# A change to a kernel

A Trainium2 kernel in raw Bass. Each change is traced through the code before it is run; then its result is given, and at the end why.

## The inputs

From the reference program:

~~~python
D_MODEL = 1024
BATCH = 1
SEQ = 256
DEPTH = 2
CHUNK = 64
N_MIXERS = 2
N_SSD_LAYERS = (DEPTH + 1) // 2
N_ATTN_LAYERS = DEPTH // 2
EPS = 1e-6
SSD_EXPAND = 2
SSD_D_INNER = SSD_EXPAND * D_MODEL
SSD_HEAD_DIM = 64
SSD_HEADS = SSD_D_INNER // SSD_HEAD_DIM
SSD_GROUPS = 4
SSD_HEADS_PER_GROUP = SSD_HEADS // SSD_GROUPS
SSD_STATE = 128
SSD_CONV = 4
SSD_CONV_CH = SSD_D_INNER + 2 * SSD_GROUPS * SSD_STATE
SSD_IN = SSD_D_INNER + SSD_CONV_CH + SSD_HEADS
ATTN_HEADS = 8
ATTN_HEAD_DIM = D_MODEL // ATTN_HEADS // 2
ATTN_V_DIM = 2 * ATTN_HEAD_DIM
ATTN_IN = 3 * D_MODEL
ROPE_THETA = 500000.0
ROPE_DIM = ATTN_HEAD_DIM // 4
Q_BLOCK = 128
D_FF = 2816
FFN_CONV = 3
N_A = DEPTH // 2
N_B = DEPTH - N_A
MEM_LEN = 256
MEM_HEADS = 4
MEM_HEAD_DIM = D_MODEL // 8
MEM_WIDTH = MEM_HEADS * MEM_HEAD_DIM
CONV_DIM = D_MODEL
CONV_WIDTH = 3
FOX_HEADS = 8
FOX_HEAD_DIM = D_MODEL // FOX_HEADS
FOX_WIDTH = FOX_HEADS * FOX_HEAD_DIM
D_FF_2 = ((8 * D_MODEL // 3 + 255) // 256) * 256
def setup_inputs(seed=0):
    out = dict(first_inputs(seed))
    for name, value in second_inputs(seed + 1).items():
        if name != "x":
            out[name + "_2"] = value
    return out
def setup_inputs(seed=0):
    import zlib
    import numpy as np
    out = dict(_drawn_inputs(seed))
    spreads = {}
    factors = {'ssd_conv_b': 2.775,
     'attn_q_norm_g': 2.885,
     'attn_k_norm_g': 2.957,
     'attn_lk1': 3.189,
     'attn_lk2': 5.004,
     'attn_subln_g': 3.048,
     'ffn_conv_b': 3.653,
     'ffn_norm_2': 4.304,
     'mix_norm_2': 2.909,
     'mem_norm_2': 8.0,
     'kv_norm_2': 8.0,
     'final_norm_2': 2.731}
    for name, (base, spread) in spreads.items():
        noise = np.random.default_rng([zlib.crc32(name.encode()), seed]).standard_normal(out[name].shape)
        drawn = base * np.exp(spread * noise) if base else spread * noise
        out[name] = __import__('jax').numpy.asarray(drawn.astype(out[name].dtype))
    for name, factor in factors.items():
        out[name] = (out[name] * factor).astype(out[name].dtype)
    return out
~~~

## The kernel

This version passes the check below. Parts that the changes do not touch are left out, as marked.

~~~python
import math
from contextlib import ExitStack, contextmanager
import numpy as np
import concourse.bass as bass
from concourse import mybir
F32 = mybir.dt.float32
F32R = mybir.dt.float32r
I32 = mybir.dt.int32
ACT = mybir.ActivationFunctionType
ALU = mybir.AluOpType
AX_X = mybir.AxisListType.X
P = 128
T = 256
TH = T // P
D = 1024
DK = D // P
EPS = 1e-6
RING = 3
# ... lines 19 to 37 left out
SSD_INNER, SSD_GROUPS, SSD_STATE, SSD_HEADS, SSD_HD, SSD_TAPS = 2048, 4, 128, 32, 64, 4
# ... lines 39 to 43 left out
SSD_XBC = SSD_INNER + 2 * SSD_GROUPS * SSD_STATE
FF = 2816
FT = FF // P
FU = FT // 2
ATT_HEADS, ATT_HD = 8, 64
# ... lines 49 to 55 left out
VALUE_COLUMNS = (10, 12, 14)
# ... lines 57 to 59 left out
        self.sem, self.n, self.step, self.loop, self.per = sem, start, step, None, 0
    def value(self, ahead=0):
        v = (self.n + ahead) * self.step
        return v if self.loop is None else v + self.loop * (self.per * self.step)
    def plus(self):
        self.n += 1
        return self.step
    def next(self, n=1):
        self.n += n
        return self.value()
# ... lines 70 to 74 left out
        self.eng, self.sem, self.all = eng, sem, {}
# ... lines 76 to 145 left out
def build_program(nc, A, out):
    with ExitStack() as ctx:
# ... lines 148 to 161 left out
        h_hi, h_lo = h[:, :, 0, :], h[:, :, 1, :]
        proj = sb("proj", [P, 40, T])
# ... lines 164 to 171 left out
        ones = sb("ones", [P, P])
        upper = sb("upper", [P, P])
# ... lines 174 to 181 left out
        log_f = cols[:, 16:32].rearrange("p (a h) -> p a h", a=TH)
# ... lines 183 to 185 left out
        S = sb("scratch", [P, 7168])
# ... lines 187 to 195 left out
        ps = ctx.enter_context(nc.psum_tensor("ps", [P, 8, 512], F32))
        STAT, FFN_STAT = 7, 3
# ... lines 198 to 228 left out
        v_last = proj[:, 8:16, :].rearrange("p (a k) t -> p a (k t)", a=TH)
# ... lines 230 to 255 left out
        def bank(b, n=2):
# ... lines 257 to 266 left out
        def vcol(name, i):
            return vec[:, bass.ds(COL[name] + i, 1)]
# ... lines 269 to 418 left out
        def _(pool):
# ... lines 420 to 430 left out
            for m, v in ((ones, 1.0), (upper, 1.0), (half_ones, 0.0),
# ... lines 432 to 441 left out
            select(upper[:], [[1, P]], 0, -1, 0.0, ALU.is_ge)
# ... lines 443 to 451 left out
        def _(pe):
# ... lines 453 to 460 left out
            cum_f_done = c("cum_f_done")
# ... lines 462 to 468 left out
            h_ready = c("h_ready")
# ... lines 470 to 474 left out
            log_f_ready = c("log_f_ready")
# ... lines 476 to 492 left out
            small_done = c("small_done")
            small_normed = c("small_normed")
            small_turned = c("small_turned")
            final_x = c("final_x")
# ... lines 497 to 502 stand in the diff
            x_taken = c("x_taken")
            state_read = c("state_read")
            y_off_ready = c("y_off_ready")
            state_ready = c("state_ready")
            su_done = c("su_done")
            sums_ready = c("sums_ready")
            turned = c("turned")
            x_staged = c("x_staged", step=16)
            y_done = c("y_done")
            y_read = c("y_read", -2)
# ... lines 513 to 519 stand in the diff
                        pe.wait_ge(lo_split.sem, lo_split.next())
                    if b is not None and reused:
                        pe.wait_ge(evacuated.sem, evacuated.value(-1))
                    evacuated.n += 1
                wh = w_hi[:, s, :].rearrange("p (k n) -> p k n", k=DK)
                wl = w_lo[:, s, :].rearrange("p (k n) -> p k n", k=DK)
                for k in ks:
                    if first:
                        pe.wait_ge(h_ready.sem, h_ready.next())
                    for a in range(2):
                        o = ps[:, 4 + s if b is None else b, a * T:(a + 1) * T]
                        if by_token:
                            tok = slice(a * P, (a + 1) * P)
                            mm(o, h_hi[:, k, tok], wh[:, k, :], start=(k == 0 and a == 0), stop=False,
                               skip_group_check=True)
# ... lines 535 to 540 stand in the diff
                        mm(o, hi, h_lo[:, k, :], start=False, stop=False, skip_group_check=True)
                        last = mm(o, lo, h_hi[:, k, :], start=False, stop=(k == DK - 1), skip_group_check=True)
                if ks[-1] == DK - 1:
                    last.then_inc(su_done.sem, su_done.plus())
                    slot[0] = (s + 1) % RING
            def wide_unit(b, first=False, ks=range(DK), reused=False):
                s = slot[0]
                if ks[0] == 0:
                    pe.wait_ge(lo_split.sem, lo_split.next())
                    if reused:
# ... lines 551 to 554 left out
                for k in ks:
                    if first:
                        pe.wait_ge(h_ready.sem, h_ready.next())
                    for a in range(2):
                        mm(ps[:, b + a, :], wh[:, k, a * P:(a + 1) * P], h[:, k, :, :].rearrange("p c t -> p (c t)"),
                           start=(k == 0), stop=False, skip_group_check=True)
                        last = mm(ps[:, b + a, 0:T], wl[:, k, a * P:(a + 1) * P], h_hi[:, k, :],
                                  start=False, stop=(k == DK - 1), skip_group_check=True)
                if ks[-1] == DK - 1:
                    last.then_inc(su_done.sem, su_done.plus())
                    slot[0] = (s + 1) % RING
            def woven(n, bank_of=lambda j: None):
                def step(t):
                    if t < 2 * n:
                        up_unit(ks=range(t % 2 * DK // 2, (t % 2 + 1) * DK // 2), b=bank_of(t // 2))
# ... lines 570 to 591 left out
            def norm_sum(squares_sum=partial, b=STAT, columns=False):
                pe.wait_ge(sums_ready.sem, sums_ready.next())
                if columns:
                    for a in range(TH):
                        mm(ps[:, b, T + a:T + a + 1], squares_sum[:, a * P:(a + 1) * P], ones[:, 0:1],
                           start=True, stop=True)
                mm(ps[:, b, 0:T], ones[:], squares_sum, start=True,
                   stop=True).then_inc(stat_done.sem, stat_done.plus())
            def more_ups(n):
                trips = n // RING if n >= 2 * RING else 0
                if trips:
                    with c.repeat(trips, {lo_split: RING, evacuated: RING, su_done: RING}):
                        for _ in range(RING):
                            up_unit()
                for _ in range(n - RING * trips):
                    up_unit()
            def second_up(squares_sum=partial, b=None, columns=False):
                up_unit(ks=range(DK // 2), b=b, reused=False)
                norm_sum(squares_sum, columns=columns)
                up_unit(ks=range(DK // 2, DK), b=b)
            def ups(n):
                up_unit(first=True)
                second_up()
                more_ups(n - 2)
            def downs(n):
                down_unit(first=True)
                trips = (n - 2) // RING if n >= 2 + 2 * RING else 0
                if trips:
                    with c.repeat(trips, {lo_split: RING, hid_ready: RING, su_done: RING}):
                        for _ in range(RING):
                            down_unit()
# ... lines 623 to 629 stand in the diff
                    norm_sum(b=FFN_STAT)
                    wide_unit(6, ks=range(DK // 2, DK))
                else:
                    turn_small(FOX_HEADS, FFN_STAT)
                    wide_unit(6)
                wide_unit(0)
                wide_unit(6, reused=True)
                pe.wait_ge(evacuated.sem, evacuated.value(-1))
                down_unit(first=True)
                with c.repeat(FU - 4, {lo_split: 3, evacuated: 2, su_done: 3, hid_ready: 1}):
                    wide_unit(4, reused=True)
                    wide_unit(6, reused=True)
                    down_unit()
                for _ in range(2):
                    wide_unit(4, reused=True)
# ... lines 645 to 650 stand in the diff
                    for a in range(2):
                        pe.wait_ge(evacuated.sem, evacuated.value(-3))
                        up_unit(b=b + a, reused=False)
                up_unit(first=True, b=4, reused=False)
                up_unit(ks=range(DK // 2), b=5, reused=False)
                norm_sum(b=FFN_STAT)
                up_unit(ks=range(DK // 2, DK), b=5)
                up_unit(b=6, reused=False)
                up_unit(b=7, reused=False)
# ... lines 660 to 679 left out
            def small_product(n):
                pe.wait_ge(small_ready.sem, small_ready.next())
                o = ps[0:n, STAT, 0:T]
                for k in range(DK):
                    mm(o, small_hi[:, k, 0:n], h_hi[:, k, :], start=(k == 0), stop=False)
                    mm(o, small_hi[:, k, 0:n], h_lo[:, k, :], start=False, stop=False)
                    last = mm(o, small_lo[:, k, 0:n], h_hi[:, k, :], start=False, stop=(k == DK - 1))
                last.then_inc(small_done.sem, small_done.plus())
            def turn_small(n, b=STAT, total=small_sum):
# ... lines 689 to 702 left out
            def decay_sums():
                pe.wait_ge(dA_ready.sem, dA_ready.next())
                mm(ps[:, STAT, 0:64], upper[:], dA, start=True, stop=True)
                mm(ps[:, STAT, 64:96], ones[:], dA[:, 0:32], start=True, stop=True)
                for a in range(TH):
                    last = mm(ps[0:SSD_HEADS, STAT, T + a * P:T + (a + 1) * P], dA[:, 32 * a:32 * a + 32], upper[:],
# ... lines 709 to 882 left out
            up_unit()
# ... lines 884 to 886 left out
            up_unit(ks=range(DK // 2))
            pe.wait_ge(cb_read.sem, cb_read.next())
            new_state(0, 1)
            up_unit(ks=range(DK // 2, DK))
            state_out(0, 1)
            up_unit(b=3, reused=False)
# ... lines 893 to 900 left out
            up_unit(first=True)
# ... lines 902 to 904 left out
            for n in range(2, 12):
                up_unit(by_token=(n >= 8))
# ... lines 907 to 914 left out
            up_unit(first=True)
            def o_sum(i):
                pe.wait_ge(o_squares.sem, o_squares.next())
                mm(ps[:, 6, :], ones[:], flat(o_sq[i]), start=True, stop=True).then_inc(o_summed.sem, o_summed.plus())
            def diff_step(t):
                part = sum(KV_PARTS[:t])
                for k in range(part, part + KV_PARTS[t]):
                    up_unit(ks=range(k % DK, k % DK + 1), b=4 + k // DK % 2, by_token=((k // DK + 1) % 4 >= 2))
# ... lines 923 to 937 left out
            ffn()
# ... lines 939 to 943 left out
            down_unit()
            more_ups(4)
            for j in range(4):
                down_unit(last=(j == 3))
# ... lines 948 to 965 stand in the diff
            up_unit(b=JOINT_UP_BANKS[2], reused=False)
            pe.wait_ge(evacuated.sem, evacuated.value(-1))
            def query_parts(t):
                part = sum(JOINT_UPS[:t])
                for k in range(part, part + JOINT_UPS[t]):
                    up_unit(ks=range(k % DK, k % DK + 1), b=JOINT_UP_BANKS[3 + k // DK])
# ... lines 972 to 988 left out
            ffn()
# ... lines 990 to 994 left out
            for a in range(TH):
                last = mm(ps[:, STAT, a:a + 1], partial[:, a * P:(a + 1) * P], ones[:, 0:1], start=True, stop=True)
            last.then_inc(stat_done.sem, stat_done.plus())
        @block.scalar
        def _(act):
# ... lines 1000 to 1021 left out
            h_hi_made = c("h_hi_made")
# ... lines 1023 to 1027 left out
            small_done = c("small_done")
# ... lines 1029 to 1058 left out
            small_landed = c("small_landed", step=16)
            source_ready = c("source_ready")
            sp_exp = c("sp_exp")
            sp_in = c("sp_in")
# ... lines 1063 to 1068 stand in the diff
            step = c("act_step")
            su_done = c("su_done")
            trig_in = c("trig_in")
            turned = c("turned")
# ... lines 1073 to 1076 left out
            def split_part(part):
# ... lines 1078 to 1080 left out
                ins = f(w_hi[:, s, half], raw[:, s, half], ACT.Copy)
# ... lines 1082 to 1085 left out
            def split(s):
                act.wait_ge(landed[s].sem, landed[s].next())
                f(w_hi[:, s, :], raw[:, s, :], ACT.Copy).then_inc(hi_split.sem, hi_split.plus())
            def split_next(trips=1):
                if unit[0] + RING < UNITS:
                    split(slot[0])
                unit[0] += trips
                slot[0] = (slot[0] + 1) % RING
# ... lines 1094 to 1096 left out
            def one_unit(work=lambda j, s: None, j=0, late=lambda j, s: None):
                act.wait_ge(su_done.sem, su_done.next())
                s = slot[0]
                work(j, s)
                split_next()
                late(j, s)
            def units(n, work=lambda j, s: None, j0=0, late=lambda j, s: None, **extra):
                trips = n // RING if n >= 2 * RING else 0
                if trips:
                    with c.repeat(trips, per_trip(**{k: RING * v for k, v in extra.items()})) as i:
                        for j in range(RING):
                            act.wait_ge(su_done.sem, su_done.next())
                            s = slot[0]
                            work(i * RING + (j0 + j), s)
                            split_next(trips)
                            late(i * RING + (j0 + j), s)
                for j in range(j0 + trips * RING, j0 + n):
                    one_unit(work, j, late)
# ... lines 1115 to 1127 left out
            def skip(j, s):
                act.wait_ge(evacuated.sem, evacuated.next())
            def logs_and_exps():
                nc.scalar.preload_act_table_set("natural_log_exp_and_others")
            def inverse_root(dst, src, scale):
                f(dst, src, ACT.Ln, bias=eps_col, scale=scale).then_inc(step.sem, step.plus())
                act.wait_ge(step.sem, step.value())
                return f(dst, dst, ACT.Exp, scale=-0.5)
            def root_columns(at):
                inverse_root(cols[:, at:at + 2], ps[:, STAT, T:T + 2],
                             1.0 / D).then_inc(columns_ready.sem, columns_ready.plus())
            def copy_low(w, b):
                f(f_in[:, w, :, :], low_part(b), ACT.Copy).then_inc(low_copied.sem, low_copied.plus())
            def norm(gain, g0, again=False, h=True, stats=True, renew=True, src=x, sq=squares, ahead=False,
                     wide=True, columns=None):
                for b in range(4):
                    if not again:
                        act.wait_ge(x_ready.sem, x_ready.next())
                    for k in (2 * b, 2 * b + 1):
                        if h:
                            f(h_hi[:, k, :], src[:, k, :], ACT.Copy,
                              scale=vcol(gain, g0 + k)).then_inc(h_hi_made.sem, h_hi_made.plus())
                if stats:
                    f(sq, src[:], ACT.Square).then_inc(squares_made.sem, squares_made.plus())
                if renew is True:
                    split_next()
                elif renew:
                    renew()
                if ahead:
                    act.wait_ge(su_done.sem, su_done.next())
                    if wide:
                        copy_low(0, 4)
                    split_next()
                if stats:
                    logs_and_exps()
                    act.wait_ge(stat_done.sem, stat_done.next())
                    inverse_root(rstd[:], ps[:, FFN_STAT if ahead else STAT, 0:T], 1.0 / D).then_inc(rstd_ready.sem, rstd_ready.plus())
                    if columns:
                        root_columns(columns)
            def feed(src, j, s):
                f(act_hi[:, s, :, :], src[:, 2 * j:2 * j + 2, :],
                  ACT.Copy).then_inc(act_hi_made.sem, act_hi_made.plus())
            def downs(n, src, order=None, ready=lambda j: None, fed=0):
                s, order = slot[0], order or range(n)
                def give(j):
                    ready(j)
                    feed(src, order[j], (s + j) % RING)
                for j in range(fed, min(RING, n)):
                    give(j)
                for j in range(n - 1):
                    act.wait_ge(su_done.sem, su_done.next())
                    if j + RING < n:
                        give(j + RING)
                    split_next()
            def ffn(conv=None, ahead=True):
                def tap_and_bias(w, tile):
                    columns()
                    for a in range(2):
                        last = f(f_out[:, w, a, :], f_in[:, w, a, :], ACT.Identity,
                                 scale=vcol("ffn_conv_w", conv * 6 * FT + 4 * FT + a + tile),
# ... lines 1188 to 1213 left out
                def give(s):
                    act.wait_ge(hidden_ready.sem, hidden_ready.next())
                    f(act_hi[:, s, :, :], hidden, ACT.Copy).then_inc(act_hi_made.sem, act_hi_made.plus())
# ... lines 1217 to 1243 left out
            def softmax_attention(kinds, between=lambda n: None):
# ... lines 1245 to 1261 left out
                def copy_turned(n):
# ... lines 1263 to 1265 left out
                    f(probs_t[n % 2][:, 0:nk], ps[:, turned_bank(kind), 0:nk],
                      ACT.Copy).then_inc(probs_copied.sem, probs_copied.plus())
                def copy_out(n):
                    kind, h, _ = steps[n]
                    act.wait_ge(out_done.sem, out_done.next())
                    f(proj[:, attention(kind)[2] + h, :], ps[:, 7, 0:T], ACT.Copy).then_inc(out_read.sem, out_read.plus())
# ... lines 1272 to 1284 left out
            def softplus(sp=sp):
# ... lines 1286 to 1289 left out
                f(sp[2], sp[1], ACT.Exp, scale=-1.0).then_inc(sp_exp.sem, sp_exp.plus())
                act.wait_ge(sp_one.sem, sp_one.next())
                f(sp[4], sp[3], ACT.Ln).then_inc(sp_ln.sem, sp_ln.plus())
            def small_weights():
                act.wait_ge(small_landed.sem, small_landed.next())
                f(small_hi[:], small_raw[:], ACT.Copy).then_inc(small_hi_made.sem, small_hi_made.plus())
# ... lines 1296 to 1304 left out
            def conv_xbc(j, s):
# ... lines 1306 to 1310 left out
                for a in range(2):
                    last = f(o[:, a, :], conv_in[:, a, :], ACT.Identity,
                             scale=vcol("ssd_conv_w", j * 2 + (3 * SSD_XBC // P + a)),
# ... lines 1314 to 1322 left out
            def take_input(b):
                if b >= 2:
                    act.wait_ge(turned.sem, b + 2)
                    f(x[:, 2 * b:2 * b + 2, :], bank(b), ACT.Copy).then_inc(x_ready.sem, 1)
                act.wait_ge(x_ready.sem, x_ready.next())
                for k in (2 * b, 2 * b + 1):
                    f(h_hi[:, k, :], x[:, k, :], ACT.Copy,
                      scale=vcol("norm_mix_g", k)).then_inc(h_hi_made.sem, h_hi_made.plus())
# ... lines 1331 to 1343 left out
            inverse_root(rstd[:], ps[:, STAT, 0:T], 1.0 / D).then_inc(rstd_ready.sem, rstd_ready.plus())
# ... lines 1345 to 1362 left out
            def take_x(g, a, b):
                act.wait_ge(turned.sem, TURNED_BEFORE_X + 2 * g + a + 1)
                f(flat(x_tok[g % 2][a]), ps[:, b, :], ACT.Copy).then_inc(x_taken.sem, x_taken.plus())
            def state_copy(g, b):
                act.wait_ge(state_done.sem, state_done.next())
                f(state[g % 2], ps[:, b, :], ACT.Copy).then_inc(state_ready.sem, state_ready.plus())
            for i, (kind, j) in enumerate(SSD_ORDER):
                if kind == "xbc":
                    one_unit(conv_xbc, j, late=silu_xbc if j not in LATE_XBC else lambda j, s: None)
                else:
                    one_unit(j=j, late=silu_z if j < 3 else lambda j, s: None)
# ... lines 1374 to 1402 left out
            def group_root(g):
                rs = group_rs[g % 3]
                act.wait_ge(group_sum.sem, group_sum.next())
                f(rs, ps[:, 5, 0:T], ACT.Ln, bias=eps_col,
                  scale=1.0 / (SSD_INNER // SSD_GROUPS)).then_inc(step.sem, step.plus())
                act.wait_ge(step.sem, step.value())
                f(rs, rs, ACT.Exp, scale=-0.5).then_inc(group_rstd.sem, group_rstd.plus())
# ... lines 1410 to 1414 left out
            logs_and_exps()
            gated_y, out_slot = proj[:, 16:32, :], 20 % RING
            def feed_out(i):
                act.wait_ge(source_ready.sem, source_ready.next())
# ... lines 1419 to 1426 stand in the diff
                    state_copy(1, 6)
                if t + 2 < SSD_STEPS:
# ... lines 1429 to 1440 stand in the diff
                    for j in GATE_ACTIVE[t]:
                        silu_z(j, None)
                    if t + 3 < SSD_STEPS:
                        logs_and_exps()
            for j in range(1, 7):
# ... lines 1446 to 1449 left out
                if j < 5:
                    feed_out(j + 3)
            norm("norm_ffn_g", 0, ahead=True, wide=False)
            ffn(conv=0)
            norm("norm_mix_g", DK, columns=VALUE_COLUMNS[0])
            def qk_square(j):
                f(qk_sq[j % 3], proj[:, 2 * j:2 * j + 2, :], ACT.Square).then_inc(qk_squares.sem, qk_squares.plus())
            def qk_root(j):
                act.wait_ge(qk_summed.sem, qk_summed.next())
                f(flat(qk_rn[j % 3]), ps[:, j % 2, :], ACT.Ln, bias=eps_col,
                  scale=1.0 / ATT_HD).then_inc(qk_logs.sem, qk_logs.plus())
                act.wait_ge(qk_logs.sem, qk_logs.value())
                f(qk_rn[j % 3], qk_rn[j % 3], ACT.Exp, scale=-0.5).then_inc(qk_rstd.sem, qk_rstd.plus())
            def part_queries(j):
                act.wait_ge(qk_rotated.sem, qk_rotated.next())
                q = proj[:, 2 * j:2 * j + 2, :]
                f(second_q[j], q, ACT.Copy, scale=halves[:, 1:2]).then_inc(step.sem, step.plus())
                act.wait_ge(step.sem, step.value())
                f(q, q, ACT.Copy, scale=halves[:, 0:1]).then_inc(q_parted.sem, q_parted.plus())
            for n in range(11):
                one_unit(late=skip)
                if n == 2:
                    act.wait_ge(trig_in.sem, trig_in.next())
                    f(sin[:], scr(5632, T), ACT.Sin).then_inc(step.sem, step.plus())
                    f(cos[:], scr(5632, T), ACT.Sin, scale=0.5).then_inc(half_sin.sem, half_sin.plus())
# ... lines 1475 to 1486 left out
            for k in range(DK):
                f(h_hi[:, k, :], mem_raw[:, k, :], ACT.Copy,
                  scale=vcol("mem_norm_2", k)).then_inc(h_hi_made.sem, h_hi_made.plus())
            split_next()
            skip(11, 0)
            act.wait_ge(stat_done.sem, stat_done.next())
            inverse_root(rstd[:], ps[:, STAT, 0:T], 1.0 / D).then_inc(rstd_ready.sem, rstd_ready.plus())
            root_columns(VALUE_COLUMNS[1])
            heads_out, out_slot = proj[:, 24:32, :], (slot[0] + 8) % RING
# ... lines 1496 to 1501 left out
            def diff_step(t):
# ... lines 1503 to 1511 left out
                if t in KV_FED:
                    act.wait_ge(source_ready.sem, source_ready.next())
                    feed(heads_out, KV_FED[t], (out_slot + KV_FED[t]) % RING)
            def heads_normed(j):
                if j == 3:
                    o_root(3)
                act.wait_ge(source_ready.sem, source_ready.next())
            softmax_attention(("diff",), diff_step)
            o_square(3)
            downs(4, heads_out, ready=heads_normed, fed=2)
            norm("norm_ffn_g", DK, ahead=True, wide=False)
            ffn(conv=1)
            norm("ffn_norm_2", 0, ahead=True)
            ffn()
            norm("mix_norm_2", 0)
            units(2, late=skip, evacuated=1)
            softmax_attention(("mem0",), woven(A_WOVEN, ahead=True))
            for j in range(2):
                feed(proj[:, 36:40, :], j, (slot[0] + 7 - A_WOVEN + j) % RING)
            units(7 - A_WOVEN, late=skip, evacuated=1)
            act.wait_ge(gated_input.sem, gated_input.next())
            for k in range(DK):
                last = f(proj[:, 28 + k, :], proj[:, 8 + k, :], ACT.Copy, scale=vcol("a_conv_w_2", 2 * DK + k))
            last.then_inc(conv_base.sem, conv_base.plus())
# ... lines 1536 to 1545 stand in the diff
            w_small_f = A["w_kvf_2"].rearrange("(k p) n -> p k n", p=P)[:, :, 2 * D:]
            act.dma_start(small_raw[:, :, 0:FOX_HEADS], w_small_f).then_inc(sem("small_landed"), 16)
            norm("kv_norm_2", 0, columns=VALUE_COLUMNS[2])
# ... lines 1549 to 1557 stand in the diff
            act.wait_ge(cum_f_read.sem, cum_f_read.next())
            act.dma_start(key_store, neg_cum[0:FOX_HEADS, :]).then_inc(keys_stored.sem, keys_stored.plus())
            one_unit(late=skip)
            act.wait_ge(keys_stored.sem, keys_stored.value())
# ... lines 1562 to 1564 left out
            one_unit(late=skip)
            mixed, out_slot = proj[:, 28:40, :], (slot[0] + 1) % RING
            def joint_step(t):
# ... lines 1568 to 1574 left out
                if t in JOINT_FED:
                    act.wait_ge(out_read.sem, out_read.value())
                    feed(mixed, MIXED_ORDER[JOINT_FED[t]], (out_slot + JOINT_FED[t]) % RING)
# ... lines 1578 to 1581 left out
            norm("ffn_norm_2", 3 * DK, ahead=True)
            ffn()
# ... lines 1584 to 1589 left out
            inverse_root(cols[:, 8:10], ps[:, STAT, 0:TH], 1.0 / D).then_inc(rstd_ready.sem, rstd_ready.plus())
            act.wait_ge(rstd_ready.sem, rstd_ready.value())
            for b in range(2):
                f(out_tok[:, 1, 512 * b:512 * b + 512], ps[:, 2 * b + 1, :], ACT.Copy,
                  scale=cols[:, 9:10]).then_inc(second_ready.sem, second_ready.plus())
        @block.vector
        def _(dve):
            v = nc.vector
            tt, stt, ts = v.tensor_tensor, v.scalar_tensor_tensor, v.tensor_scalar
# ... lines 1599 to 1607 left out
            cum_f_done = c("cum_f_done")
# ... lines 1609 to 1627 left out
            h_hi_made = c("h_hi_made")
            h_ready = c("h_ready")
# ... lines 1630 to 1640 left out
            log_f_ready = c("log_f_ready")
# ... lines 1642 to 1665 left out
            small_done = c("small_done")
# ... lines 1667 to 1671 left out
            source_ready = c("source_ready")
# ... lines 1673 to 1687 left out
            def f32(ap):
                return ap.bitcast(F32)
# ... lines 1690 to 1698 left out
            def split(s):
                dve.wait_ge(hi_split.sem, hi_split.next())
                tt(w_lo[:, s, :], raw[:, s, :], f32(w_hi[:, s, :]),
                   ALU.subtract).then_inc(lo_split.sem, lo_split.plus())
            def split_next(trips=1):
                if unit[0] + RING < UNITS:
                    split(slot[0])
                unit[0] += trips
                slot[0] = (slot[0] + 1) % RING
            def per_trip(**extra):
                return {hi_split: RING, lo_split: RING, su_done: RING, **{c(k): n for k, n in extra.items()}}
            def one_unit(work, j):
                dve.wait_ge(su_done.sem, su_done.next())
                work(j, slot[0])
                split_next()
            def units(n, work, j0=0, **extra):
                trips = n // RING if n >= 2 * RING else 0
                if trips:
                    with c.repeat(trips, per_trip(**{k: RING * m for k, m in extra.items()})) as i:
                        for j in range(RING):
                            dve.wait_ge(su_done.sem, su_done.next())
                            work(i * RING + (j0 + j), slot[0])
                            split_next(trips)
                for j in range(j0 + trips * RING, j0 + n):
                    one_unit(work, j)
# ... lines 1724 to 1739 left out
            def scale(w):
# ... lines 1741 to 1743 left out
            def to_proj(first):
                def work(j, s):
                    evacuate(proj[:, bass.ds(j * 2 + first, 2), :], s)
                return work
            def by_token(dst, b, at):
                tt(dst, bank(b), each(cols[:, at:at + 2], T), ALU.mult).then_inc(evacuated.sem, evacuated.plus())
# ... lines 1750 to 1754 left out
            def residual(scale=1.0):
                def take(b):
                    dve.wait_ge(bank_summed.sem, bank_summed.next())
                    t = x[:, 2 * b:2 * b + 2, :]
                    stt(t, bank(b), scale, t, ALU.mult, ALU.add).then_inc(x_ready.sem, x_ready.plus())
# ... lines 1760 to 1766 left out
            def norm(gain, g0, take=None, stats=True, renew=True, src=x, sq=squares, total=partial,
                     ahead=False, wide=True):
                for b in range(5):
                    if take and b < 4:
                        take(b)
                    for k in (2 * b - 2, 2 * b - 1):
                        if gain and k >= 0:
                            dve.wait_ge(h_hi_made.sem, h_hi_made.next())
                            stt(h_lo[:, k, :], src[:, k, :], vcol(gain, g0 + k), f32(h_hi[:, k, :]),
                                ALU.mult, ALU.subtract).then_inc(h_ready.sem, h_ready.plus())
                if take and renew is True:
                    split_next()
                if stats:
                    dve.wait_ge(squares_made.sem, squares_made.next())
                    add_chunks(sq, total)
                if renew is True:
                    split_next()
                elif renew:
                    renew()
                if ahead:
                    dve.wait_ge(su_done.sem, su_done.next())
                    if wide:
                        merge(0, 4)
                    split_next()
                if stats:
                    dve.wait_ge(rstd_ready.sem, rstd_ready.next())
            def feed(src, j, s):
                dve.wait_ge(act_hi_made.sem, act_hi_made.next())
                tt(act_lo[:, s, :, :], src[:, 2 * j:2 * j + 2, :], f32(act_hi[:, s, :, :]),
                   ALU.subtract).then_inc(hid_ready.sem, hid_ready.plus())
            def downs(n, src, order=None, prepare=lambda j: None, behind=False, fed=0, between=lambda j: None):
                s, order = (slot[0] + behind) % RING, order or range(n)
                def give(j):
                    prepare(j)
                    feed(src, order[j], (s + j) % RING)
                for j in range(fed, min(RING, n)):
                    give(j)
                    if behind and j == 0:
                        split_next()
                for j in range(n - 1):
                    dve.wait_ge(su_done.sem, su_done.next())
                    if j + RING < n:
                        give(j + RING)
                    if j < n - 2:
                        split_next()
                    between(j)
            def ffn(conv=None, ahead=True):
# ... lines 1814 to 1855 left out
                def give(s):
                    dve.wait_ge(act_hi_made.sem, act_hi_made.next())
                    tt(act_lo[:, s, :, :], hidden, f32(act_hi[:, s, :, :]),
                       ALU.subtract).then_inc(hid_ready.sem, hid_ready.plus())
# ... lines 1860 to 1892 left out
            def norm_small(n, total=small_sum):
                dve.wait_ge(small_done.sem, small_done.next())
# ... lines 1895 to 1926 left out
            def small_weights(n):
                dve.wait_ge(small_hi_made.sem, small_hi_made.next())
                tt(small_lo[:, :, 0:n], small_raw[:, :, 0:n], f32(small_hi[:, :, 0:n]),
                                         ALU.subtract).then_inc(small_ready.sem, small_ready.plus())
# ... lines 1931 to 1981 left out
            def first_low(k):
                dve.wait_ge(h_hi_made.sem, h_hi_made.next())
                stt(h_lo[:, k, :], x[:, k, :], vcol("norm_mix_g", k), f32(h_hi[:, k, :]),
                    ALU.mult, ALU.subtract).then_inc(h_ready.sem, h_ready.plus())
# ... lines 1986 to 2052 left out
            def decay_columns():
                dve.wait_ge(cumsum_done.sem, cumsum_done.next())
                v.tensor_copy(a_cs, ps[:, STAT, 0:64]).then_inc(step.sem, step.plus())
                v.tensor_copy(ssd_rows[0:SSD_HEADS, :],
                              ps[0:SSD_HEADS, STAT, T:2 * T]).then_inc(rows_copied.sem, rows_copied.plus())
                dve.wait_ge(step.sem, step.value())
                tt(dec, ps[:, STAT, 64:96], a_cs[:, 0:32], ALU.subtract).then_inc(decay_in.sem, decay_in.plus())
                dve.wait_ge(dt_logs.sem, dt_logs.next())
                tt(neg_acs, dt_log, a_cs, ALU.subtract).then_inc(step.sem, step.plus())
# ... lines 2062 to 2142 left out
            def norm_tiles(i):
# ... lines 2144 to 2148 left out
                ins.then_inc(source_ready.sem, source_ready.plus())
            gated_y, out_slot = proj[:, 16:32, :], 20 % RING
            def feed_out(i):
                feed(gated_y, i, (out_slot + i) % RING)
# ... lines 2153 to 2210 left out
            stt(ang, turns, -TWO_PI_HI, ang, ALU.mult, ALU.add).then_inc(step.sem, step.plus())
            dve.wait_ge(step.sem, step.value())
            stt(ang, turns, -TWO_PI_LO, ang, ALU.mult, ALU.add).then_inc(step.sem, step.plus())
# ... lines 2214 to 2224 left out
            def finish_tables():
# ... lines 2226 to 2230 left out
                tt(lam_col, cols[:, 5:6], cols[:, 4:5], ALU.subtract).then_inc(step.sem, step.plus())
                dve.wait_ge(step.sem, step.value())
                ts(lam_col, lam_col, -LAMBDA_INIT, None, ALU.add).then_inc(step.sem, step.plus())
                ts(subln_col, vcol("attn_subln_g", 0), 1.0 - LAMBDA_INIT, None, ALU.mult).then_inc(step.sem, step.plus())
# ... lines 2235 to 2252 left out
            for n in range(3, 11):
                dve.wait_ge(su_done.sem, su_done.next())
                if n < 8:
                    to_proj(0)(n, slot[0])
                else:
                    if n == 8:
                        dve.wait_ge(columns_ready.sem, columns_ready.next())
                    by_token(v_tok[:, :, T * (n - 8):T * (n - 7)], 4 + slot[0], VALUE_COLUMNS[0])
# ... lines 2261 to 2267 left out
            by_token(v_tok[:, :, T * 3:T * 4], 4 + slot[0], VALUE_COLUMNS[0])
            for k in range(DK):
                dve.wait_ge(h_hi_made.sem, h_hi_made.next())
                stt(h_lo[:, k, :], mem_raw[:, k, :], vcol("mem_norm_2", k), f32(h_hi[:, k, :]),
                    ALU.mult, ALU.subtract).then_inc(h_ready.sem, h_ready.plus())
            split_next()
            def to_memory(j, s):
# ... lines 2275 to 2278 left out
                else:
                    by_token(mem_v[:, l, :, T * (i - 2):T * (i - 1)], 5 - j % 2, VALUE_COLUMNS[1])
            heads_out, out_slot = proj[:, 24:32, :], (slot[0] + 8) % RING
            def norm_heads(i):
                dve.wait_ge(o_rstd.sem, o_rstd.next())
                o = proj[:, 24 + 2 * i:26 + 2 * i, :]
                stt(o, o, subln_col, o_rs[i], ALU.mult, ALU.mult).then_inc(source_ready.sem, source_ready.plus())
            def diff_step(t):
# ... lines 2287 to 2296 left out
                if t in KV_FED:
                    feed(heads_out, KV_FED[t], (out_slot + KV_FED[t]) % RING)
# ... lines 2299 to 2301 left out
            downs(4, heads_out, prepare=lambda j: norm_heads(3) if j == 3 else None, fed=2)
            norm("norm_ffn_g", DK, residual(), ahead=True, wide=False)
            ffn(conv=1)
            norm("ffn_norm_2", 0, residual(), ahead=True)
            ffn()
            norm("mix_norm_2", 0, residual(0.5))
            units(2, queries_to_proj(24), evacuated=1)
            softmax_attention(("mem0",), woven(A_WOVEN, to_proj(8), 1, ahead=True))
            dve.wait_ge(out_read.sem, out_read.next(ATT_HEADS + MEM_HEADS))
            for j in range(2):
                feed(proj[:, 36:40, :], j, (slot[0] + 7 - A_WOVEN + j) % RING)
            units(7 - A_WOVEN, to_proj(8), 1 + A_WOVEN, evacuated=1)
# ... lines 2314 to 2319 left out
            for d in (1, 2):
                for k in range(DK):
                    o = proj[:, 28 + k, d:T]
                    stt(o, proj[:, 8 + k, 0:T - d], vcol("a_conv_w_2", (2 - d) * DK + k), o,
                        ALU.mult, ALU.add).then_inc(step.sem, step.plus())
                if d == 1:
# ... lines 2326 to 2349 stand in the diff
            dve.wait_ge(cum_f_done.sem, cum_f_done.next())
            v.tensor_copy(cum_f, ps[:, STAT, T:T + 16].rearrange("p (a h) -> p a h",
                                                                 a=TH)).then_inc(step.sem, step.plus())
            ts(neg_cum[0:FOX_HEADS, :], ps[0:FOX_HEADS, STAT, 0:T], -1.0, None,
               ALU.mult).then_inc(cum_f_read.sem, cum_f_read.plus())
            norm("mix_norm_2", DK, residual(0.5))
            memory_queries = queries_to_proj(24, JOINT_UP_BANKS)
            last_queries = queries_to_proj(16, JOINT_UP_BANKS[2:])
            units(2, memory_queries, evacuated=1)
            mixed, out_slot = proj[:, 28:40, :], (slot[0] + 1) % RING
# ... lines 2360 to 2368 left out
            def joint_step(t):
# ... lines 2370 to 2374 left out
                if t in JOINT_FED:
                    feed(mixed, MIXED_ORDER[JOINT_FED[t]], (out_slot + JOINT_FED[t]) % RING)
# ... lines 2377 to 2388 left out
            norm("ffn_norm_2", 3 * DK, residual(), ahead=True)
            ffn()
            take = residual(0.5)
            for b in range(4):
                take(b)
                dve.wait_ge(x_ready.sem, x_ready.value())
                for k in (2 * b, 2 * b + 1):
                    ins = ts(gained[:, k, :], x[:, k, :], vcol("final_norm_2", k), None, ALU.mult)
# ... lines 2397 to 2411 left out
    for name, value in inputs.items():
# ... lines 2413 to 2420 left out
~~~

## The check

Each version is built for the chip and then run in the instruction-level simulator with its race detector on. The run must end, and the outputs must be finite and agree with the reference within bounds. A version can fail by a data race, a semaphore race, a deadlock, NaN or inf, wrong values, a read of memory that it has not written, or a refusal by the build. The simulator fills memory that was never written with NaN and refuses most reads of bytes that still belong to an earlier tile. The race detector takes semaphore waits and drains, with what follows from them, as order. Queue order serves between TensorE's matmuls and transposes, except in the row-tile case below; on another engine it does not order a compute instruction's write after an earlier compute instruction's read, whatever the distance. It also counts as data races, when nothing orders them, two engines on one PSUM bank and 32-partition quadrant, reads included; two matmuls from different row tiles of one tiling mode into one bank and quadrant; and two Pool instructions in which different Q7 cores both read or both write the same 16 partitions, the cores being counted from each operand's start partition. A wait on an engine's compute instruction covers its earlier compute instructions. Most reads of SBUF or PSUM bytes last written under another tensor's name are refused, padding included.

## Change 1, to the kernel above

~~~diff
--- before.py
+++ after.py
@@ -497,6 +497,7 @@
             exps_done = c("exps_done")
             small_ready = c("small_ready")
             staged = c("staged", step=16)
+            h_left = c("h_left")
             stat_done = c("stat_done")
             state_done = c("state_done")
             x_dec_ready = c("x_dec_ready")
@@ -513,7 +514,7 @@
             y_squares = c("y_squares")
             group_rstd = c("group_rstd")
             slot = [0]
-            def up_unit(first=False, ks=range(DK), b=None, reused=True, split=True, by_token=False):
+            def up_unit(first=False, ks=range(DK), b=None, reused=True, split=True, by_token=False, leaving=False):
                 s = slot[0]
                 if ks[0] == 0:
                     if split:
@@ -535,6 +536,8 @@
                             mm(o, h_hi[:, k, tok], wl[:, k, :], start=False, stop=False, skip_group_check=True)
                             last = mm(o, h_lo[:, k, tok], wh[:, k, :], start=False, stop=(k == DK - 1),
                                       skip_group_check=True)
+                            if leaving and a == 1 and k < DK - 1:
+                                last.then_inc(h_left.sem, h_left.plus())
                             continue
                         hi, lo = wh[:, k, a * P:(a + 1) * P], wl[:, k, a * P:(a + 1) * P]
                         mm(o, hi, h_hi[:, k, :], start=(k == 0 and a == 0), stop=False, skip_group_check=True)
@@ -623,7 +626,7 @@
                 for _ in range(n - 2 - RING * trips):
                     down_unit()
                 down_unit(last=True)
-            def ffn(stats=True):
+            def ffn(stats=True, ending=lambda: None):
                 wide_unit(4, first=True)
                 if stats:
                     wide_unit(6, ks=range(DK // 2))
@@ -645,6 +648,7 @@
                     wide_unit(6, reused=True)
                 down_unit()
                 down_unit()
+                ending()
                 down_unit(last=True)
             def conv_ffn():
                 def pair(b):
@@ -948,18 +952,21 @@
             ffn()
             up_unit(first=True)
             second_up(columns=True)
-            for n in range(2, 8):
+            for n in range(2, 7):
                 up_unit(by_token=(n >= 4))
             small_product(FOX_HEADS)
-            ffn(stats=False)
-            pe.wait_ge(log_f_ready.sem, log_f_ready.next())
-            mm(ps[0:8, STAT, 0:P], log_f[:, 0, :], upper[:], start=True, stop=True)
-            mm(ps[0:8, STAT, P:T], log_f[:, 0, :], ones[:], start=True, stop=False)
-            mm(ps[0:8, STAT, P:T], log_f[:, 1, :], upper[:], start=False, stop=True)
-            mm(ps[:, STAT, T:T + 8], upper[:], log_f[:, 0, :], start=True, stop=True)
-            mm(ps[:, STAT, T + 8:T + 16], ones[:], log_f[:, 0, :], start=True, stop=False)
-            mm(ps[:, STAT, T + 8:T + 16], upper[:], log_f[:, 1, :], start=False,
-               stop=True).then_inc(cum_f_done.sem, cum_f_done.plus())
+            up_unit(by_token=True, leaving=True)
+            def forgetting_sums():
+                pe.wait_ge(evacuated.sem, evacuated.value())
+                pe.wait_ge(log_f_ready.sem, log_f_ready.next())
+                mm(ps[0:8, STAT, 0:P], log_f[:, 0, :], upper[:], start=True, stop=True)
+                mm(ps[0:8, STAT, P:T], log_f[:, 0, :], ones[:], start=True, stop=False)
+                mm(ps[0:8, STAT, P:T], log_f[:, 1, :], upper[:], start=False, stop=True)
+                mm(ps[:, STAT, T:T + 8], upper[:], log_f[:, 0, :], start=True, stop=True)
+                mm(ps[:, STAT, T + 8:T + 16], ones[:], log_f[:, 0, :], start=True, stop=False)
+                mm(ps[:, STAT, T + 8:T + 16], upper[:], log_f[:, 1, :], start=False,
+                   stop=True).then_inc(cum_f_done.sem, cum_f_done.plus())
+            ffn(stats=False, ending=forgetting_sums)
             pe.wait_ge(cum_f_read.sem, cum_f_read.next())
             up_unit(first=True, b=JOINT_UP_BANKS[0], reused=False)
             second_up(b=JOINT_UP_BANKS[1])
@@ -1063,6 +1070,7 @@
             sp_ln = c("sp_ln")
             sp_one = c("sp_one")
             squares_made = c("squares_made")
+            h_left = c("h_left")
             stat_done = c("stat_done")
             state_done = c("state_done")
             state_ready = c("state_ready")
@@ -1419,8 +1427,6 @@
                 feed(gated_y, i, (out_slot + i) % RING)
             for t in range(SSD_STEPS):
                 g = t // 2
-                if t >= 4:
-                    feed_out(t - 4)
                 if t % 2 and t >= 3:
                     group_root(g - 1)
                 if t == 0:
@@ -1429,12 +1435,16 @@
                     two_exps(t + 2)
                 if t in (2, 4):
                     state_copy(g + 1, 6)
+                if 3 <= t < 6:
+                    feed_out(t - 3)
                 if t in (1, 3):
                     take_x(g + 2, 0, 6)
                     take_x(g + 2, 1, 5)
                 if t in SSD_RENEWED:
                     act.wait_ge(su_done.sem, su_done.next())
                     split_next()
+                if t == 6:
+                    feed_out(3)
                 if t % 2:
                     group_square(g)
                 if t in GATE_ACTIVE:
@@ -1536,10 +1546,15 @@
             for j in range(2):
                 act.wait_ge(su_done.sem, su_done.next())
                 split_next()
-            units(4, late=skip, evacuated=1)
+            out_slot = (slot[0] + 4) % RING
+            for j in range(4):
+                one_unit(late=skip)
+                if j < 3:
+                    act.wait_ge(source_ready.sem, source_ready.next())
+                    feed(proj[:, 28:36, :], j, (out_slot + j) % RING)
             def convolved(j):
                 act.wait_ge(source_ready.sem, source_ready.next())
-            downs(4, proj[:, 28:36, :], ready=convolved)
+            downs(4, proj[:, 28:36, :], ready=convolved, fed=3)
             norm("ffn_norm_2", DK, ahead=True)
             ffn()
             act.wait_ge(small_free.sem, small_free.next())
@@ -1549,9 +1564,17 @@
             act.wait_ge(small_landed.sem, small_landed.next())
             f(small_hi[:, :, 0:FOX_HEADS], small_raw[:, :, 0:FOX_HEADS],
               ACT.Copy).then_inc(small_hi_made.sem, small_hi_made.plus())
-            units(8, late=skip, evacuated=1)
-            act.wait_ge(small_done.sem, small_done.next(2))
-            norm("ffn_norm_2", 2 * DK, again=True, stats=False, renew=None)
+            units(7, late=skip, evacuated=1)
+            for k in range(DK):
+                if k < DK - 1:
+                    act.wait_ge(h_left.sem, h_left.next())
+                else:
+                    act.wait_ge(su_done.sem, su_done.next())
+                f(h_hi[:, k, :], x[:, k, :], ACT.Copy,
+                  scale=vcol("ffn_norm_2", 2 * DK + k)).then_inc(h_hi_made.sem, h_hi_made.plus())
+            split_next()
+            skip(7, None)
+            small_done.n += 2
             softplus()
             ffn(ahead=False)
             norm("mix_norm_2", DK)
@@ -2326,24 +2349,35 @@
                     dve.wait_ge(su_done.sem, su_done.next())
                     split_next()
                 dve.wait_ge(step.sem, step.value())
-            units(3, to_proj(0), evacuated=1)
-            dve.wait_ge(su_done.sem, su_done.next())
-            to_proj(0)(3, slot[0])
-            dve.wait_ge(evacuated.sem, evacuated.value())
+            out_slot = (slot[0] + 4) % RING
             def gate_convolved(j):
+                dve.wait_ge(evacuated.sem, evacuated.value())
                 o = proj[:, 28 + 2 * j:30 + 2 * j, :]
                 tt(o, o, proj[:, 2 * j:2 * j + 2, :], ALU.mult).then_inc(source_ready.sem, source_ready.plus())
-            downs(4, proj[:, 28:36, :], prepare=gate_convolved, behind=True)
+            for j in range(3):
+                dve.wait_ge(su_done.sem, su_done.next())
+                to_proj(0)(j, slot[0])
+                gate_convolved(j)
+                split_next()
+                feed(proj[:, 28:36, :], j, (out_slot + j) % RING)
+            one_unit(to_proj(0), 3)
+            downs(4, proj[:, 28:36, :], prepare=gate_convolved, fed=3)
             norm("ffn_norm_2", DK, residual(), ahead=True)
             ffn()
             norm("kv_norm_2", 0, residual(0.5))
             small_weights(FOX_HEADS)
             units(4, to_proj(0), evacuated=1)
             dve.wait_ge(columns_ready.sem, columns_ready.next())
-            for j in range(4):
-                one_unit(lambda j, s: by_token(v_last[:, :, T * j:T * (j + 1)], 4 + s, VALUE_COLUMNS[2]), j)
+            def last_values(j, s):
+                by_token(v_last[:, :, T * j:T * (j + 1)], 4 + s, VALUE_COLUMNS[2])
+            for j in range(3):
+                one_unit(last_values, j)
             norm_small(FOX_HEADS)
-            norm("ffn_norm_2", 2 * DK, stats=False, renew=None)
+            for k in range(DK):
+                dve.wait_ge(h_hi_made.sem, h_hi_made.next())
+                stt(h_lo[:, k, :], x[:, k, :], vcol("ffn_norm_2", 2 * DK + k), f32(h_hi[:, k, :]),
+                    ALU.mult, ALU.subtract).then_inc(h_ready.sem, h_ready.plus())
+            one_unit(last_values, 3)
             softplus(True, gate_bias, FOX_HEADS, FFN_STAT)
             ts(log_f, sp[7][:, :, 0:FOX_HEADS], -1.0, None, ALU.mult).then_inc(log_f_ready.sem, log_f_ready.plus())
             ffn(ahead=False)
~~~

### Trace

1. The diff, hunk by hunk:
 - PE and ACT gain a counter, `h_left`.
 - `up_unit` gains `leaving`; token units then increment `h_left` after `a == 1` of each k below 7.
 - `ffn` gains `ending`, called before its last down unit.
 - PE kv part: seven units, `small_product`, then the eighth unit with `leaving`; the forgetting sums (bank 7) move into `ending`.
 - ACT, SSD steps: `feed_out(0..3)` move to t = 3, 4, 5, 6.
 - ACT and DVE, convolution: three feeds move between the four gate units; `downs` gets `fed=3`.
 - ACT kv: `units(7)`, then eight `h_hi` writes behind `h_left` or `su_done`; the `small_done` wait becomes a count.
 - DVE kv: three value units, `norm_small`, eight `h_lo` writes, and only then the fourth value unit.

2. `h_left` count. In the leaving unit k = 0..6 gives seven increments. ACT takes `h_left.next()` for k = 0..6 and `su_done.next()` for k = 7, where `last.then_inc(su_done...)` fires. `units(7)` makes two trips of three plus one unit, seven `su_done` waits, so k = 7 takes the eighth. The counts agree.

3. Can `h_hi[k]` be overwritten while PE still reads it? The last reader in k is the `a == 1` matmul that carries the increment, and the Trainium skill's TensorE page says matmuls complete in program order. `small_product` precedes this unit on PE, so its reads of `h_hi` and `h_lo` are covered too, which replaces the dropped `small_done` wait. DVE writes `h_lo[k]` behind `h_hi_made`, which follows ACT's wait. No race on `h`.

4. Convolution. On DVE, `to_proj(0)(j)` increments `evacuated`, `gate_convolved` waits for its value, and `feed` waits `act_hi_made`, which ACT raises after `source_ready`. Feeds 0, 1, 2 go to slots `out_slot + j`, three different ones; the two memory downs that used `act_hi` before were already passed by two `su_done` waits. Feed 3 is given in `downs` at j = 0, after the first down's `su_done`. ACT and DVE both have `fed=3`. This closes.

5. SSD feeds. Root 0 is issued at t = 3 before `feed_out(0)`, root 1 at t = 5 before `feed_out(2)`, so each feed's source has its root issued. `feed_out(3)` reuses the slot of feed 0 and needs unit 20's `su_done`; it stands after the `SSD_RENEWED` wait, but the set and DVE's steps are left out. Nothing printed shows a fault.

6. Forgetting sums. Bank 7 is also the second bank of `wide_unit(6)`, so the sums need it evacuated: `pe.wait_ge(evacuated.sem, evacuated.value())` supplies that, and `log_f_ready` supplies `log_f`. DVE waits `cum_f_done` after its `ffn`. The sums close.

7. The delayed fourth value unit. DVE now runs the eight `stt` into `h_lo`, each incrementing `h_ready`, and only then `one_unit(last_values, 3)`, which reads `bank(4 + s)`. Formerly all eight evacuations preceded the `h_lo` writes in DVE's order, so `h_ready` told PE that the kv banks were read. Does anything else now hold PE off that bank?

8. The next PE unit is `wide_unit(4, first=True)`, with `reused` False. Its printed waits are `lo_split.next()` and, per k, `h_ready.next()`; the `evacuated` wait stands under `if reused:`. Lines 551 to 554 are left out, at the place of that wait's body and of the `wh` and `wl` names used below. It writes `ps[:, b + a, :]` for a = 0, 1, that is banks 4 and 5, beginning at k = 0.

9. Which bank holds the last value unit? Units counted: SSD 20, and `out_slot` is `20 % RING`; SSD out 8 gives 28. An ffn is 22 up plus 11 down = 33, giving 61. Attention 12 gives 73, memory keys and values 8 (`slot[0] + 8`) give 81, out 4 gives 85. Two ffns of 33 give 151. The convolution mixer is 2 + 8 + 2 + 4 + 4 = 20, giving 171; another ffn gives 204. The kv units are 204 to 211. 211 = 3·70 + 1, so s = 1 and the last value unit is in bank 5.

10. Does `lo_split` cover it? The wide unit is number 212, whose slot was freed by unit 209, the second value unit. DVE's `split_next` for that came two units before `last_values` j = 3. The split that follows the late evacuation serves unit 214, `wide_unit(0)`. So unit 212 can start with that read still outstanding.

11. Does `h_ready` cover it? For k = 0 PE needs only the first `stt`; DVE has seven more before `by_token`. For k = 7 all eight are done, still before `by_token`. The wait on `small_normed` in `turn_small` comes after `wide_unit(4)`, so it cannot help, and `evacuated.value()` in `forgetting_sums` is far later.

12. By hand: PE finishes unit 211 and raises `su_done`; `h_ready` for k = 0 is probably already there, so unit 212 writes bank 4, then bank 5 with `start=True`, overwriting the last 256 value columns. DVE meanwhile issues `h_lo[7]` and then reads bank 5 over all partitions with nothing ordering it against those matmuls. That is a TensorE write and a VectorE read of one bank and quadrant, which the Trainium skill's PSUM page calls a collision. The slot count is not critical: with s = 0 bank 4 is hit the same way, and with s = 2 `wide_unit(6)` also lacks an `evacuated` wait in print.

13. Deadlock check. ACT's k = 7 wait needs only PE unit 211, whose split and bank are ready; DVE's `h_lo` loop needs only ACT; ACT's `skip(7, None)` needs DVE's late unit. There is no cycle.

14. Weighing: the `h` handoff and the convolution feeds are ordered, but moving the last bank evacuation behind the `h_ready` increments removes the only order between DVE's read of bank 5 and the first wide unit's write. The detector should report this on any schedule; the values would also be wrong, but the race is met first. The remaining doubt is in the left-out lines of `wide_unit`.

Verdict before the run: it fails with a data race (chance of passing: 7 in 100).

### Result

The version failed with a data race.

~~~text
PsumBankConflict: PSUM bank conflict (core 0): DVE READ(ps) and the earlier PE WRITE(ps) both use PSUM bank 5, partitions 0-31, and nothing orders them: the earlier instruction is PE instruction #9879 and engine DVE is only synchronized with PE instructions through #9859.
Prior Instruction I-8786 :  PE Matmult out=[dt.float32@ps_set+2560:[[4096, 128], [1, 256]]] in=[dt.float32r@normed_set+2048:[[4096, 128], [1, 256]], dt.float32r@weights_lo_set+5248:[[6144, 128], [1, 128]]] start_tensor_calc=False stop_tensor_calc=False tile_size=(128, 128) tile_position=(0, 0) 
Current Instruction I-15655 : DVE TensorTensor wait:S[su_done]>=205 out=[dt.float32@proj_set+2816:[[10240, 128], [1024, 2], [1, 256]]] in=[dt.float32@ps_set+2560:[[4096, 128], [1, 512]], dt.float32@columns_set+14:[[64, 128], [1, 2], [0, 256]]] op=AluOpType.mult  update:S[evacuated]++1
~~~

## Trying a fix

Steps 7 to 12 found it: DVE's `last_values` j = 3 (output `proj_set+2816`) reads bank 5 beside PE's unit 212 (`weights_lo_set+5248`: slot 2, k = 4, a = 1). PE must wait for that `evacuated` increment; waiting there keeps the early `h` handoff.

~~~diff
--- before.py
+++ after.py
@@ -967,4 +967,5 @@
                 mm(ps[:, STAT, T + 8:T + 16], upper[:], log_f[:, 1, :], start=False,
                    stop=True).then_inc(cum_f_done.sem, cum_f_done.plus())
+            pe.wait_ge(evacuated.sem, evacuated.value())
             ffn(stats=False, ending=forgetting_sums)
             pe.wait_ge(cum_f_read.sem, cum_f_read.next())
~~~

PE's counter includes all eight kv units, so the wait covers the last `by_token` before any wide unit writes banks 4 to 7. DVE reaches that read through `h_left`, `h_hi_made` and unit 211's `su_done`, all of which need nothing from the waiting PE, so no cycle forms. Later increments of `evacuated` follow the wait. The remaining risk is a fault hidden further on, chiefly in `forgetting_sums`, whose bank 7 order rests partly on left-out lines; its printed waits look sufficient. Chance of passing: 86 in 100.

The patched version passed the check.

The pass confirms that waiting for all eight kv evacuations closes the reported conflict without a deadlock; the patched version was not run on a chip. The patch cures the fault. It gives up any overlap of the last evacuation with the opening wide unit, but keeps the early `h` writes. Moving `one_unit(last_values, 3)` before DVE's `h_lo` loop would also restore the order, at the cost of delaying those writes.

## Why change 1 failed

The deciding rule, from the check and from the Trainium skill's PSUM page, is that two engines must be ordered on a bank and quadrant, reads included. Before the change DVE's program order supplied this: all eight evacuations stood before the `h_lo` writes, so PE's waits on `h_ready` covered them. A chip could collide there, or read overwritten values (not run).

The trace in hindsight. Step 7 asked the deciding question, and steps 8 to 12 followed it to the reported pair, bank 5 included. The count of 212 units fits `su_done>=205` if the last down unit of each of seven groups raises another counter instead. That is inferred, since `down_unit` is not printed; DVE's `downs`, which waits on `su_done` only n - 1 times, agrees with it. Step 8 rested on left-out lines of `wide_unit`; the failing run settles that they hold no wait that orders this unit. Step 5 rested on the unprinted `SSD_RENEWED` and DVE steps; the patched version keeps those feeds and passes, so in the simulator they hold. The same pass supports steps 3, 4, 6 and 13. No second fault showed.

To carry over. When a PSUM evacuation is moved behind the increments that release the next matmul unit, list the waits that still stand before its writes, those ahead of the unit included, and check for each bank it writes that one of them is met only after the last read of that bank.
